# A change to a kernel

A Trainium2 kernel in Tile. Each change is traced through the code before it is run; then its result is given, and at the end why.

## The inputs

From the reference program:

~~~python
D_MODEL = 1024
BATCH = 1
SEQ = 512
DEPTH = 2
CHUNK = 64
HEAD_DIM = 64
N_HEADS_ATTN = 8
N_IDX_HEADS = 4
IDX_DIM = 64
TOPK_MAX = 256
Q_BLOCK = 64
N_HEADS_RET = 4
N_HEADS_MLSTM = 4
CONV_WIDTH = 4
ROPE_THETA = 10000.0
N_EXPERTS = 16
N_GROUPS = 4
EXPERTS_PER_GROUP = N_EXPERTS // N_GROUPS
TOP_K_EXPERTS = 2
D_FF_EXPERT = 256
LN_EPS = 1e-5
MIX_ATTN = N_HEADS_ATTN * HEAD_DIM
MIX_RET = N_HEADS_RET * HEAD_DIM
MIX_MLSTM = N_HEADS_MLSTM * HEAD_DIM
D_MIX = MIX_ATTN + MIX_RET + MIX_MLSTM
DEEPNORM_ALPHA = (2.0 * DEPTH) ** 0.25
DEEPNORM_BETA = (8.0 * DEPTH) ** -0.25
SPLIT_SIZES = (
    MIX_ATTN, MIX_ATTN, MIX_ATTN,
    N_IDX_HEADS * IDX_DIM, IDX_DIM, N_IDX_HEADS,
    MIX_RET, MIX_RET, MIX_RET, MIX_RET,
    MIX_MLSTM, MIX_MLSTM, MIX_MLSTM, MIX_MLSTM,
    N_HEADS_MLSTM, N_HEADS_MLSTM,
)
IN_PROJ_WIDTH = sum(SPLIT_SIZES)
SPLIT_OFFSETS = tuple(int(v) for v in np.cumsum((0,) + SPLIT_SIZES)[:-1])
SPLIT_POINTS = SPLIT_OFFSETS[1:]
B_CONV = 4
def setup_inputs(seed=0):
    out = dict(first_inputs(seed))
    for name, value in second_inputs(seed + 1).items():
        if name != "x":
            out[name + "_2"] = value
    return out
def setup_inputs(seed=0):
    import zlib
    import numpy as np
    out = dict(_drawn_inputs(seed))
    spreads = {}
    factors = {'i_bias': 48.627,
     'conv_b': 4.725,
     'rwkv_w1_2': 5.692,
     'rwkv_w2_2': 5.326,
     'rwkv_k_k_2': 3.105,
     'rwkv_ln_g_2': 3.053,
     'rwkv_ln_b_2': 6.87,
     'attn_q_g_2': 8.0,
     'attn_k_g_2': 8.0}
    for name, (base, spread) in spreads.items():
        noise = np.random.default_rng([zlib.crc32(name.encode()), seed]).standard_normal(out[name].shape)
        drawn = base * np.exp(spread * noise) if base else spread * noise
        out[name] = jnp.asarray(drawn.astype(out[name].dtype))
    for name, factor in factors.items():
        out[name] = (out[name] * factor).astype(out[name].dtype)
    return out
~~~

## The kernel

This version passes the check below. Parts that the changes do not touch are left out, as marked.

~~~python
import numpy as np
from contextlib import ExitStack, contextmanager
import concourse.bass as bass
import concourse.bacc as bacc
import concourse.tile as tile
from concourse import mybir
from concourse.bass_utils import run_bass_kernel_spmd
F32 = mybir.dt.float32
F32R = mybir.dt.float32r
I32 = mybir.dt.int32
U32 = mybir.dt.uint32
AF = mybir.ActivationFunctionType
OP = mybir.AluOpType
AX = mybir.AxisListType
PSUM = bass.MemoryType.PSUM
D = 1024
S = 512
# ... lines 18 to 22 left out
MXP = dict(g=2, s=4, t=2)
MXW = (22, 0)
WRAW = 3
MOEW = (3, 4)
BLK = 96
ODP = dict(g=3, s=3, t=2)
ODL = dict(lanes=2, every=2, room=2)
MXL = dict(lanes=3, every=1, room=1)
MIX_ORDER = (("r", 0), ("r", 1), ("a", 0), ("a", 1), ("m", 0), ("a", 2), ("m", 1), ("a", 3))
def wtiles(w, c=128):
    k, n = w.shape
# ... lines 34 to 36 left out
def constants():
# ... lines 38 to 40 left out
    c["ropesign"] = np.where(np.arange(128) // 32 % 2 == 0, f(-1.0), f(1.0))[:, None].astype(f)
# ... lines 42 to 48 left out
    tab = np.where((x - ki)[None] >= 0, tab, 0.0)
# ... lines 50 to 54 left out
    c["causneg"] = np.where(s[:, None] > s[None, :], f(NEG), f(0.0)).astype(f)
# ... lines 56 to 64 left out
    c["neginc"] = np.where(row <= t64, f(0.0), f(NEG)).astype(f)
# ... lines 66 to 80 left out
def layout(i):
# ... lines 82 to 85 left out
    a["pos"] = np.ascontiguousarray(i["positions"])
# ... lines 87 to 147 left out
    a["w_moe"] = wm
# ... lines 149 to 153 left out
class Net:
    def __init__(self, tc, I, ctx):
        self.tc, self.nc, self.I = tc, tc.nc, I
        self.ctx = ctx
        self.const = ctx.enter_context(tc.tile_pool(name="const", bufs=1))
        self.small = ctx.enter_context(tc.tile_pool(name="small", bufs=2))
        self.lnp = ctx.enter_context(tc.tile_pool(name="lnp", bufs=1))
        self.wp = ctx.enter_context(tc.tile_pool(name="wp", bufs=1))
# ... lines 162 to 173 left out
        nc.vector.memset(self.lnh[:, 0:1], float(-0.5 * np.log(128.0) - np.log(2.0)))
        nc.vector.memset(self.lnh[:, 1:2], float(-np.log(2.0)))
        dram = ctx.enter_context(tc.tile_pool(name="dram", bufs=1, space=bass.MemoryType.DRAM))
        self.hbuf = [dram.tile([S, D], F32, name=f"hbuf{l}") for l in range(2)]
        self.obuf = [dram.tile([128, S], F32, name=f"obuf{k}") for k in range(8)]
        self.xbuf = [dram.tile([D, S], F32, name=f"xbuf{n}") for n in range(3)]
        self.xres = dram.tile([D, S], F32, name="xres")
        self.gbuf = dram.tile([2, 4, S], F32, name="gbuf")
        self.ybuf = [dram.tile([2 * S, D], F32, name=f"ybuf{l}") for l in range(2)]
    def uid(self):
        self.n = getattr(self, "n", 0) + 1
        return self.n
    def tmp(self, bufs=8):
        return self.small.tile([128, S], F32, name="tmp", tag="tmp", bufs=bufs)
    def load(self, name, shape, ap=None, pool=None, eng=None):
        t = (pool or self.const).tile(shape, F32, name=f"c_{name}_{self.uid()}")
        (eng or self.nc.gpsimd).dma_start(t, self.I[name] if ap is None else ap)
        return t
    @contextmanager
    def psum(self, **banks):
        if getattr(self, "ps", None) is not None:
            self.ps_ctx.__exit__(None, None, None)
        old = getattr(self, "banks", None)
        def begin(b):
            self.banks = b
            self.ps_ctx = self.tc.tile_pool(name="ps", bufs=1, space=PSUM)
            self.ps = self.ps_ctx.__enter__()
        begin(banks)
        yield
        self.ps_ctx.__exit__(None, None, None)
        self.ps = None
        if old is not None:
            begin(old)
# ... lines 207 to 216 stand in the diff
        nc.scalar.activation(hi, raw, AF.Copy)
        lo = (pool or self.wp).tile(list(raw.shape), F32R, name="wlo", tag="wlo", bufs=bufs[1])
        nc.vector.tensor_tensor(lo, raw, hi.bitcast(F32), op=OP.subtract)
        return hi, lo
    def split(self, pool, src, name, shape):
        hi = pool.tile(shape, F32R, name=name + "hi")
        lo = pool.tile(shape, F32R, name=name + "lo")
        self.nc.scalar.activation(hi, src, AF.Copy)
        self.nc.vector.tensor_tensor(lo, src, hi.bitcast(F32), op=OP.subtract)
        return hi, lo
    def mm3(self, p, w, x, nk=8):
        nc = self.nc
        whi, wlo = w
        xhi, xlo = x
        for k in range(nk):
            for n, (a, b) in enumerate(((whi, xhi), (whi, xlo), (wlo, xhi))):
                nc.tensor.matmul(p, a[:, k, :], b[:, k, :], start=(k == 0 and n == 0), stop=(k == nk - 1 and n == 2))
    def gemm(self, wap, x, nk=8, n=1024):
        w = self.weights(wap, n, nk)
        p = self.pt("g")
        self.mm3(p, w, x, nk)
        return p
    def rope_tables(self):
        nc, I = self.nc, self.I
        with self.tc.tile_pool(name="rope", bufs=1) as tp:
            pos = tp.tile([128, S], I32, name="pos")
            nc.gpsimd.dma_start(pos, I["pos"].to_broadcast([128, S]))
            inv = self.load("invfreq", [128, 1], pool=tp)
            posf = tp.tile([128, S], F32, name="posf")
            nc.vector.tensor_copy(posf, pos)
            ang = tp.tile([128, S], F32, name="ang")
            nc.vector.tensor_scalar(ang, posf, inv, None, op0=OP.mult)
            MAGIC = 12582912.0
            n = tp.tile([128, S], F32, name="n")
            nc.vector.tensor_scalar(n, ang, float(1.0 / (2 * np.pi)), MAGIC, op0=OP.mult, op1=OP.add)
            nc.vector.tensor_scalar(n, n, MAGIC, None, op0=OP.subtract)
# ... lines 253 to 259 left out
            self.sin = self.first.tile([128, S], F32, name="sin")
            self.cos = self.first.tile([128, S], F32, name="cos")
# ... lines 262 to 268 left out
    def ada_begin(self):
        nc, I = self.nc, self.I
        self.cact = self.first.tile([128, D], F32, name="cact")
        nc.sync.dma_start(self.cact, I["c"].to_broadcast([128, D]))
        nc.scalar.activation(self.cact, self.cact, AF.Silu)
        self.mods = [self.first.tile([128, 48], F32, name=f"mod{l}") for l in range(2)]
        bias = [self.load("b_ada", [128, 48], I["b_ada"][l], pool=self.first) for l in range(2)]
# ... lines 276 to 279 left out
    def ada(self, pool, l, m, eng, bufs):
        raw = pool.tile([128, D], F32, name="adaw", tag="adaw", bufs=bufs)
        eng.dma_start(raw, self.I["w_ada"][l, m])
        self.nc.vector.tensor_tensor_reduce(raw, raw, self.cact, 1.0, self.bias[l][:, m:m + 1], op0=OP.mult, op1=OP.add,
                                            accum_out=self.mods[l][:, m:m + 1])
    def affine_split(self, pool, X, scale, shift, tag="h"):
        nc = self.nc
        hi = pool.tile([128, 8, S], F32R, name=tag + "hi", tag="acthi")
        lo = pool.tile([128, 8, S], F32R, name=tag + "lo", tag="actlo")
        for k in range(8):
            t = self.tmp()
            nc.vector.tensor_scalar(t, X[:, k, :], scale[:, k:k + 1], shift[:, k:k + 1], op0=OP.mult, op1=OP.add)
            nc.scalar.activation(hi[:, k, :], t, AF.Copy)
            nc.vector.tensor_tensor(lo[:, k, :], t, hi[:, k, :].bitcast(F32), op=OP.subtract)
        return hi, lo
# ... lines 295 to 307 left out
    def attend(self, t, q, k, v, bias, scale, out):
# ... lines 309 to 313 left out
        nm = self.small.tile([128, 2], F32, name="nm", bufs=4)
# ... lines 315 to 326 left out
    def attention(self, u, bias, scale):
# ... lines 328 to 331 left out
        on = self.w2().rearrange("p (t d) -> p t d", t=4)
        for hh in range(2):
            b = slice(64 * hh, 64 * hh + 64)
# ... lines 335 to 343 left out
    def weave(self, feeder, cores, lanes, every, room, side=iter(())):
        live, tick = [None] * lanes, 0
# ... lines 346 to 356 left out
        for _ in side:
            pass
    def mixers(self, l, h, res, gain, columns=(), debug=None):
        nc, I, tc = self.nc, self.I, self.tc
        small = self.small
        W = lambda j: self.gemm(I["w_in"][l, j], h)
        with ExitStack() as st:
# ... lines 364 to 377 left out
            r4 = slice(64, 68)
# ... lines 379 to 382 left out
            def index(u):
                for t in (3, 2, 1):
# ... lines 385 to 396 left out
                    for r in range(16):
                        m8 = small.tile([128, 8], F32, name="m8")
# ... lines 399 to 404 left out
            def gates(mix):
# ... lines 406 to 410 left out
                nc.vector.scalar_tensor_tensor(lf[r4], mix[r4], 0.0, t1[r4], op0=OP.min, op1=OP.subtract)
# ... lines 412 to 414 left out
                nc.vector.tensor_tensor(mix[r4], t1[r4], B[r4], op=OP.subtract)
# ... lines 416 to 430 left out
            def att_prep(u):
                m = u["m"]
                for n in ("k", "q"):
                    t = self.w2()
                    self.rope(W({"k": 3, "q": 7}[n] + m), t)
# ... lines 436 to 438 left out
                natural(W(11 + m), v)
# ... lines 440 to 445 left out
            def ret_prep(u):
                m = u["m"]
                for n, j in (("k", 17), ("q", 15)):
                    t = self.w2()
                    self.rope(W(j + m), t)
# ... lines 451 to 453 left out
                natural(W(19 + m), v)
                u["v"] = v
                yield
                p = W(21 + m)
# ... lines 458 to 463 left out
            def ret_core(u):
                q, k, v = u["q"], u["k"], u["v"]
                yr = self.w2().rearrange("p (i d) -> p i d", i=4)
                for hh in range(2):
                    b = slice(64 * hh, 64 * hh + 64)
# ... lines 469 to 492 left out
            def ml_prep(u):
                m = u["m"]
                for n, j in (("q", m), ("k", 2 + m)):
                    o = self.w2()
                    self.conv_silu(W(23 + j), cw, j, o, cb)
# ... lines 498 to 501 left out
                p = W(27 + m)
# ... lines 503 to 510 left out
                nc.scalar.activation(t1, W(29 + m), AF.Tanh, scale=0.5)
# ... lines 512 to 518 left out
            def ml_core(u):
                q, k, mv, mo = u["q"], u["k"], u["v"], u["o"]
                yn = A.tile([128, 4, 2, 65], F32, name="yn", tag="yn", bufs=1)
                for h2 in range(2):
                    hh = 2 * u["m"] + h2
                    b = slice(64 * h2, 64 * h2 + 64)
# ... lines 525 to 527 left out
                    for j in range(4):
                        dm = small.tile([128, 128], F32, name="dm")
# ... lines 530 to 551 left out
                den = small.tile([128, 4, 2], F32, name="den")
# ... lines 553 to 570 left out
            def feed():
                u = {"iq": [self.w2() for _ in range(2)], "ik": self.w2()}
                mix = self.w2()
                p = W(2)
# ... lines 575 to 577 left out
                for m in range(2):
                    self.rope(W(m), u["iq"][m])
# ... lines 580 to 595 left out
    def out_partial(self, w, units, nk, res, gain, debug=None):
        nc = self.nc
        while not all("done" in u for u in units if u["out"] < nk):
            yield
        self.o = self.pair("ohi", "olo")
        for k in range(nk):
# ... lines 602 to 604 left out
        for m in range(8):
# ... lines 606 to 609 left out
            p = self.gemm(w[m, :, 0:nk], tuple(x[:, 0:nk] for x in self.o), nk, 128 * nk)
# ... lines 611 to 616 left out
    def out_rest(self, units, nk, debug=None):
        for k in range(nk, 8):
            self.split_out(self.o, k, debug)
    def out_last(self, w, nk):
        n = 8 - nk
        per = 8 // n
        for m in range(8):
            if m % per == 0:
                ww = self.weights(w[m:m + per, :, nk:].rearrange("m p k c -> p m (k c)"), 1024, per)
            p = self.pt("g")
            self.mm3(p, tuple(x[:, m % per].rearrange("p (k c) -> p k c", k=n) for x in ww), tuple(x[:, nk:] for x in self.o), n)
            yield p
    def split_out(self, o, k, debug=None):
# ... lines 630 to 635 left out
        nc.vector.tensor_tensor(o[1][:, k, :], t, o[0][:, k, :].bitcast(F32), op=OP.subtract)
# ... lines 637 to 651 left out
    def open_group(self, p):
        n = p.shape[-1]
# ... lines 654 to 669 left out
    def center(self, X, m, st):
        self.nc.vector.tensor_tensor(X[:, m, :], X[:, m, :], st["mean"], op=OP.subtract)
        self.sumsq(st, X[:, m, :], m, True)
    def rstd(self, st, eps):
        v = self.small.tile([128, 4], F32, name="ln_v")
# ... lines 675 to 684 left out
    def fold(self, gain, bias, scale, shift, name):
        nc = self.nc
        a = self.small.tile([128, 8], F32, name=name + "_a")
        b = self.small.tile([128, 8], F32, name=name + "_b")
        nc.vector.tensor_tensor(a, gain, scale, op=OP.mult)
        nc.vector.tensor_tensor(b, bias, scale, op=OP.mult)
        nc.vector.tensor_tensor(b, b, shift, op=OP.add)
        return a, b
    def moe_consts(self):
        nc = self.nc
        F = self.first
        self.wr = self.load("w_router", [128, 8, 16], pool=F)
        self.br = self.load("b_router", [128, 16], self.I["b_router"].to_broadcast([128, 16]), pool=F)
        self.iota = self.load("iota", [128, 128], pool=F)
        self.before = self.load("before", [128, 128], pool=F)
        self.tokid = self.load("tokid", [128, 4, 16], pool=F)
        self.order = self.load("order", [128, 16], pool=F)
    def router(self, fa, fb):
        nc = self.nc
        w = self.lnp.tile([128, 8, 16], F32, name="wrf", tag="wrf")
        nc.vector.tensor_tensor(w, self.wr, fa[:, :, None].to_broadcast([128, 8, 16]), op=OP.mult)
        p = self.pt("t")
        nc.tensor.matmul(p[:, 0:128], self.mean, w.rearrange("p k e -> p (k e)"), start=True, stop=True)
        for m in range(8):
            nc.tensor.matmul(p[:, 128:144], fb[:, m:m + 1].to_broadcast([128, 128]), self.wr[:, m, :], start=(m == 0), stop=(m == 7))
        mu = self.small.tile([128, 16], F32, name="wmean")
        nc.vector.tensor_reduce(mu, p[:, 0:128].rearrange("p (k e) -> p e k", k=8), axis=AX.X, op=OP.add)
        nc.vector.tensor_tensor(w, w, mu[:, None, :].to_broadcast([128, 8, 16]), op=OP.subtract)
        cb = self.small.tile([128, 16], F32, name="cb")
        nc.vector.tensor_copy(cb, p[:, 128:144])
        diag = [self.tmp() for _ in range(2)]
        for m in range(8):
            nc.vector.tensor_scalar(diag[m // 4][:, (m % 4) * 128:(m % 4) * 128 + 128], self.ident, fa[:, m:m + 1], None, op0=OP.mult)
        fbr = [self.tmp() for _ in range(2)]
        for q in range(2):
            nc.scalar.activation(fbr[q], self.spread(fb[:, 4 * q:4 * q + 4]), AF.Copy)
        return w, cb, diag, fbr
    def logits(self, st, X, m, w):
        if m == 0:
            st["logits"] = self.pt("t")[0:16, :]
        self.nc.tensor.matmul(st["logits"], w[:, m, :], X[:, m, :], start=(m == 0), stop=(m == 7))
    def moe(self, l, X, st, diag, fbr, cb, lng, lnb, mod, st2, ctxpool):
        nc, I, tc, small = self.nc, self.I, self.tc, self.small
        act = ctxpool
        hbuf = self.hbuf[l]
        ybuf = self.ybuf[l]
# ... lines 731 to 736 stand in the diff
            for i in range(4):
                nc.tensor.transpose(pl[:, 16 * i:16 * i + 16], lT[:, i * 128:(i + 1) * 128], self.ident[0:16, 0:16])
            hn = act.tile([128, 4, 1024], F32, name="hn", tag="actlo")
            for m in range(8):
                self.center(X, m, st)
                p = self.pt("t")
                for i in range(4):
                    nc.tensor.matmul(p[:, i * 128:(i + 1) * 128], X[:, m, i * 128:(i + 1) * 128],
# ... lines 745 to 755 stand in the diff
            nc.vector.tensor_tensor(sc, sc, cb[:, None, :].to_broadcast([128, 4, 16]), op=OP.add)
            nc.scalar.activation(sc, sc, AF.Sigmoid)
            bi = T("bi")
            nc.vector.tensor_tensor(bi, sc, self.br[:, None, :].to_broadcast([128, 4, 16]), op=OP.add)
            b2 = bi.rearrange("p i (x two) -> p (i x) two", two=2)
            A, B = T("A", (128, 32)), T("B", (128, 32))
            nc.vector.tensor_tensor(A, b2[:, :, 0], b2[:, :, 1], op=OP.max)
            nc.vector.tensor_tensor(B, b2[:, :, 0], b2[:, :, 1], op=OP.min)
            A2 = A.rearrange("p (x two) -> p x two", two=2)
            B2 = B.rearrange("p (x two) -> p x two", two=2)
            m1, m2, u = T("m1", (128, 16)), T("m2", (128, 16)), T("u", (128, 16))
            nc.vector.tensor_tensor(m1, A2[:, :, 0], A2[:, :, 1], op=OP.max)
            nc.vector.tensor_tensor(m2, A2[:, :, 0], A2[:, :, 1], op=OP.min)
            nc.vector.tensor_tensor(u, B2[:, :, 0], B2[:, :, 1], op=OP.max)
            nc.vector.tensor_tensor(m2, m2, u, op=OP.max)
            nc.vector.tensor_tensor(m1, m1, m2, op=OP.add)
            def first_max(v, n, name):
                mx = T(name + "m", (128, 4))
                oh = T(name, (128, 4, n))
                od = self.order[:, None, :n].to_broadcast([128, 4, n])
                nc.vector.tensor_reduce(mx, v, axis=AX.X, op=OP.max)
                nc.vector.tensor_tensor(oh, v, mx[:, :, None].to_broadcast([128, 4, n]), op=OP.is_equal)
                nc.vector.tensor_tensor(oh, oh, od, op=OP.mult)
                nc.vector.tensor_reduce(mx, oh, axis=AX.X, op=OP.max)
                nc.vector.tensor_tensor(oh, od, mx[:, :, None].to_broadcast([128, 4, n]), op=OP.is_equal)
                return oh
            og = first_max(m1.rearrange("p (i g) -> p i g", i=4), 4, "og")
            ex = T("ex", (128, 16, 4))
            nc.vector.tensor_scalar(ex, og.rearrange("p i g -> p (i g)")[:, :, None].to_broadcast([128, 16, 4]),
                                    1.0e30, -1.0e30, op0=OP.mult, op1=OP.add)
            ex16 = ex.rearrange("p (i g) e -> p i (g e)", i=4)
            bm = T("bm")
            nc.vector.tensor_tensor(bm, bi, ex16, op=OP.add)
            o1 = first_max(bm, 16, "o1")
            nc.vector.scalar_tensor_tensor(bm, o1, -2.0e30, bm, op0=OP.mult, op1=OP.add)
            o2 = first_max(bm, 16, "o2")
            sel = T("sel")
            nc.vector.tensor_tensor(sel, o1, o2, op=OP.add)
            info = T("info", (128, 4, 16, 3))
            w = T("w")
            nc.vector.tensor_tensor(w, sc, sel, op=OP.mult)
            ws = T("ws", (128, 4))
            nc.vector.tensor_reduce(ws, w, axis=AX.X, op=OP.add)
            nc.vector.reciprocal(ws, ws)
            nc.vector.tensor_tensor(info[:, :, :, 2], w, ws[:, :, None].to_broadcast([128, 4, 16]), op=OP.mult)
            nc.vector.tensor_copy(info[:, :, :, 0], self.tokid)
            nc.vector.scalar_tensor_tensor(info[:, :, :, 1], o2, float(S), self.tokid, op0=OP.mult, op1=OP.add)
            pb = self.pt("s")
            self_flat = sel.rearrange("p i e -> p (i e)")
            nc.tensor.matmul(pb[:, 0:64], self.before, self_flat, start=True, stop=True)
            nc.tensor.matmul(pb[:, 64:128], self.ones[:, 0:128], self_flat, start=True, stop=True)
            pos = T("pos")
            tot = T("tot")
            nc.vector.tensor_copy(pos, pb[:, 0:64].rearrange("p (i e) -> p i e", i=4))
            nc.vector.tensor_copy(tot, pb[:, 64:128].rearrange("p (i e) -> p i e", i=4))
            for i in range(1, 4):
                nc.vector.tensor_tensor(pos[:, i, :], pos[:, i, :], tot[:, i - 1, :], op=OP.add)
                nc.vector.tensor_tensor(tot[:, i, :], tot[:, i, :], tot[:, i - 1, :], op=OP.add)
            nc.vector.scalar_tensor_tensor(pos, pos, 1.0, sel, op0=OP.add, op1=OP.mult)
            nc.vector.tensor_scalar(pos, pos, -1.0, None, op0=OP.add)
            most = T("most", (128, 1))
# ... lines 817 to 834 stand in the diff
                                             bounds_check=S - 1, oob_is_err=False)
                return {"ids": ids, "gw": gw, "x": x}
            def turn(u):
                x = u["x"]
                xhi = P.tile([128, 8, BLK], F32R, name="xhi", tag="xhi", bufs=2)
                xlo = P.tile([128, 8, BLK], F32R, name="xlo", tag="xlo", bufs=2)
                for q in range(2):
                    p = self.pt("t")
                    for k in range(4):
                        nc.tensor.transpose(p[:, k * BLK:(k + 1) * BLK], x[:, (4 * q + k) * 128:(4 * q + k + 1) * 128],
                                            self.ident[0:BLK, 0:BLK])
                    c = slice(4 * q, 4 * q + 4)
                    pr = p[:, 0:4 * BLK].rearrange("p (k t) -> p k t", k=4)
                    nc.scalar.activation(xhi[:, c, :], pr, AF.Copy)
                    nc.vector.tensor_tensor(xlo[:, c, :], pr, xhi[:, c, :].bitcast(F32), op=OP.subtract)
                u["xT"] = xhi, xlo
            def up(u, wunit):
                xhi, xlo = u["xT"]
                pg = self.pt("g")[0:BLK]
                for half in range(2):
                    c = slice(256 * half, 256 * half + 256)
                    for q in range(2):
                        whi, wlo = wunit(2 * half + q)
                        for k in range(4):
                            for n, (a, b) in enumerate(((xhi, whi), (xlo, whi), (xhi, wlo))):
                                nc.tensor.matmul(pg[:, c], a[:, 4 * q + k, :], b[:, k * 256:(k + 1) * 256],
                                                 start=(q == 0 and k == 0 and n == 0), stop=(q == 1 and k == 3 and n == 2))
                gs = P.tile([BLK, 256], F32, name="gs", tag="gs", bufs=2)
                nc.scalar.activation(gs, pg[:, 0:256], AF.Silu)
                nc.vector.scalar_tensor_tensor(gs, pg[:, 256:512], u["gw"], gs, op0=OP.mult, op1=OP.mult)
                u["gs"] = gs
            def flip(u):
                gs = u["gs"]
                p = self.pt("t")
                for k in range(2):
                    nc.tensor.transpose(p[:, k * BLK:(k + 1) * BLK], gs[:, k * 128:(k + 1) * 128], self.ident[0:BLK, 0:BLK])
                ghi = P.tile([128, 2 * BLK], F32R, name="ghi", tag="ghi", bufs=2)
                glo = P.tile([128, 2 * BLK], F32R, name="glo", tag="glo", bufs=2)
                nc.scalar.activation(ghi, p[:, 0:2 * BLK], AF.Copy)
                nc.vector.tensor_tensor(glo, p[:, 0:2 * BLK], ghi.bitcast(F32), op=OP.subtract)
                u["g"] = ghi, glo
            def down(u, wunit):
                ghi, glo = u["g"]
                py = [self.pt("g")[0:BLK], self.pt("g")[0:BLK]]
                for k in range(2):
                    whi, wlo = wunit(4 + k)
                    c = slice(BLK * k, BLK * k + BLK)
                    for n, (a, b) in enumerate(((ghi, whi), (glo, whi), (ghi, wlo))):
                        for z in range(2):
                            nc.tensor.matmul(py[z], a[:, c], b[:, 512 * z:512 * z + 512],
                                             start=(k == 0 and n == 0), stop=(k == 1 and n == 2))
                y = P.tile([BLK, 1024], F32, name="y", tag="y", bufs=2)
                nc.scalar.activation(y[:, 0:512], py[0], AF.Copy)
# ... lines 888 to 893 stand in the diff
                    pe = P.tile([128, 4], F32, name="pe")
                    nc.vector.tensor_copy(pe, pos[:, :, bass.ds(e, 1)].rearrange("p i e -> p (i e)"))
                    ie = P.tile([128, 4, 3], F32, name="ie")
# ... lines 897 to 923 stand in the diff
                    rb = self.spread(v, "s")
                    for m in range(8):
# ... lines 926 to 932 stand in the diff
                for n in range(2):
                    nc.sync.dma_start(t[:, n], ybuf.rearrange("(c i p) n -> c p i n", p=128, c=2)[n, :, :, 256 * q:256 * q + 256])
                nc.vector.tensor_tensor(t[:, 0], t[:, 0], t[:, 1], op=OP.add)
                for m in (2 * q, 2 * q + 1):
                    p = self.pt("t")
# ... lines 938 to 945 stand in the diff
        rb = self.spread(self.rstd(st, 1e-6))
        hi, lo = self.pair(tag + "hi", tag + "lo")
        for k in range(8):
            t = self.tmp()
            nc.vector.scalar_tensor_tensor(t, X[:, k, :], g[:, k:k + 1], rb, op0=OP.mult, op1=OP.mult)
            nc.scalar.activation(hi[:, k, :], t, AF.Copy)
            nc.vector.tensor_tensor(lo[:, k, :], t, hi[:, k, :].bitcast(F32), op=OP.subtract)
        return hi, lo
    def split_rows(self, t, k, hl):
        nc = self.nc
        nc.scalar.activation(hl[0][:, k, :], t, AF.Copy)
# ... lines 957 to 973 stand in the diff
        tl = lambda: self.w2().rearrange("p (c t) -> p c t", c=8)
        eye = self.masks[:, 8, :]
        def each(out, a, b):
            for x in range(8):
                for r in (slice(0, 64), slice(64, 128)):
                    nc.tensor.matmul(out[r, x, :], a[r, x, :], eye[r] if b is None else b[r, x, :], start=True, stop=True)
        def bank():
            return self.pt("s").rearrange("p (c t) -> p c t", c=8)
        Sv = tl()
        nc.vector.tensor_tensor(Sv, NT, bc(self.masks[:, 0, :]), op=OP.mult)
        nc.vector.tensor_tensor(Sv, Sv, bc(eye), op=OP.add)
        p = bank()
        each(p, Sv, None)
        Tv = tl()
        nc.scalar.activation(Tv, p, AF.Copy)
        yield
        for n in range(1, 6):
            off = tl()
            nc.vector.tensor_tensor(off, NT, bc(self.masks[:, n, :]), op=OP.mult)
            p = bank()
            each(p, off, Tv)
            Y = off
            nc.vector.tensor_tensor(Y, p, bc(eye), op=OP.add)
            yield
            if n < 5:
                p2 = bank()
                each(p2, Sv, Y)
                Tv = tl()
                nc.scalar.activation(Tv, p2, AF.Copy)
            p = bank()
            each(p, Y, Sv)
            Sv = tl()
            nc.scalar.activation(Sv, p, AF.Copy)
# ... lines 1007 to 1030 left out
        nc, I, tc = self.nc, self.I, self.tc
# ... lines 1032 to 1061 left out
    def lora(self):
        nc, I, h = self.nc, self.I, self.h
        mu = self.rw["mu"]
        for n in range(2):
            raw = self.wp.tile([128, 8, 128], F32, name="wraw", tag="wraw", bufs=WRAW)
            nc.sync.dma_start(raw, I["lora_w"][n])
            wb = self.wp.tile([128, 8, 128], F32, name="wraw", tag="wraw", bufs=WRAW)
            for q, c in ((0, slice(0, 64)), (1, slice(64, 128))) if n == 0 else ((2, slice(0, 128)),):
                nc.vector.tensor_tensor(wb[:, :, c], raw[:, :, c], mu[:, q, :, None].to_broadcast([128, 8, c.stop - c.start]),
                                        op=OP.mult)
            nc.vector.tensor_tensor(raw, raw, wb, op=OP.subtract)
            pb = self.pt("g")
            self.mm3(pb, self.halves(wb), h)
# ... lines 1075 to 1078 left out
            self.mm3(pa, self.halves(raw), h)
# ... lines 1080 to 1097 left out
    def rwkv_prep(self, u):
# ... lines 1099 to 1103 left out
        c = slice(128 * m, 128 * m + 128)
        AT = self.w4().rearrange("p (z t) -> p z t", z=2)
        mixed = []
        for n in range(3):
# ... lines 1108 to 1112 left out
            nc.vector.tensor_tensor(o, xs[:, 0:S], xs[:, 1:], op=OP.subtract)
# ... lines 1114 to 1150 left out
        nc.vector.tensor_tensor(e, cs, sg, op=OP.subtract)
# ... lines 1152 to 1156 left out
        eL = self.small.tile([128, 8], F32, name="rw_eL", bufs=4)
# ... lines 1158 to 1165 left out
    def rwkv_core(self, u):
# ... lines 1167 to 1170 left out
        c = slice(128 * m, 128 * m + 128)
        halves = (slice(0, 64), slice(64, 128))
        v3 = lambda x: x.rearrange("p (c t) -> p c t", c=8)
        N = lambda: self.w2().rearrange("p (j h t) -> p j h t", j=4, h=2)
        flat = lambda x: x.rearrange("p j h t -> p (j h) t")
        def scores(x, ma, mr):
            for hh in range(2):
                pv = self.pt("s").rearrange("p (j z t) -> p j z t", j=4, z=2)
                for ch in range(8):
                    cc = slice(64 * ch, 64 * ch + 64)
                    nc.tensor.matmul(pv[halves[ch % 2], ch // 2], x[halves[hh], cc], AT[halves[hh], :, cc], start=True, stop=True)
# ... lines 1182 to 1189 left out
        def each(out, pairs, c2s=(0, 1)):
            for j in range(4):
                for hh in range(2):
                    for c2 in c2s:
                        q = halves[c2]
# ... lines 1195 to 1201 left out
        iv = self.invert(flat(NT), inv)
# ... lines 1203 to 1225 left out
        each(lambda j, hh, c2: p[halves[c2], j, hh], [(ka, vn)])
# ... lines 1227 to 1233 left out
        for q in range(2):
            p = self.pt("s").rearrange("p (j h z) -> p j h z", j=2, h=2)
            for j in range(2):
                for hh in range(2):
                    for c2 in range(2):
                        rr = halves[c2]
# ... lines 1240 to 1244 left out
        He, GT, QT = flat(kn), flat(bn), flat(NT)
        pc = [self.pt("s").rearrange("p (z j d) -> p z j d", z=2, j=4) for _ in range(2)]
        for c2 in range(2):
            each(lambda j, hh, c2: pc[c2][halves[hh], 0, j], [(bn, U0), (kn, vn)], (c2,))
            each(lambda j, hh, c2: pc[c2][halves[hh], 1, j], [(Wn, bn)], (c2,))
# ... lines 1250 to 1255 left out
        def chain(ch):
            pz = self.pt("s")
            for hh in range(2):
                rr = halves[hh]
# ... lines 1260 to 1263 left out
        for c2 in range(2):
            p = self.pt("s")[:, :256].rearrange("p (j d) -> p j d", j=4)
            each(lambda j, hh, c2: p[halves[hh], j], [(Wn, br)], (c2,))
# ... lines 1267 to 1270 left out
        each(lambda j, hh, c2: p[halves[c2], j, hh], [(kr, vn), (br, U0)])
        y = flat(ka)
        nc.scalar.activation(y, flat(p), AF.Copy)
# ... lines 1274 to 1282 left out
        for hh in range(2):
            pz = self.pt("s")[:, :256].rearrange("p (j d) -> p j d", j=4)
            for ch in range(8):
                if ch:
                    nc.tensor.matmul(pz[halves[ch % 2], ch // 2], QT[halves[hh], ch, :], Z[halves[hh], ch, :],
# ... lines 1288 to 1302 left out
    def head_norm2(self, y, eps, factor=1.0):
        nc = self.nc
        s = self.small.tile([128, 8], F32, name="hn_s")
        nc.vector.tensor_reduce(s, y, axis=AX.X, op=OP.add)
        nc.vector.tensor_scalar(s, s, 1.0 / 64, None, op0=OP.mult)
        nc.vector.tensor_tensor(y, y, s[:, :, None].to_broadcast([128, 8, 64]), op=OP.subtract)
        sq = self.tmp().rearrange("p (g d) -> p g d", g=8)
        nc.scalar.activation(sq, y, AF.Square)
        v = self.small.tile([128, 8], F32, name="hn_v")
# ... lines 1312 to 1316 left out
        nc, I, d = self.nc, self.I, self.gd
# ... lines 1318 to 1327 left out
    def gdn_consts(self, A):
        nc, I, d = self.nc, self.I, self.gd
# ... lines 1330 to 1332 left out
        rb, ra = slice(0, 4), slice(32, 36)
# ... lines 1334 to 1374 left out
    def gdn_prep(self, u):
        nc, d, pr = self.nc, self.gd, u["m"]
        v3 = lambda z: z.rearrange("p (c t) -> p c t", c=8)
        KQ = [self.w4().rearrange("p (c z t) -> p c z t", c=8, z=2) for _ in range(2)]
# ... lines 1379 to 1412 left out
    def gdn_core(self, u):
        nc, d, pr = self.nc, self.gd, u["m"]
        rb, ra = slice(0, 4), slice(32, 36)
        G, gl, psel, ng = d["G"], d["gl"], d["psel"], d["ng"]
        KQ, VP = u["KQ"], u["VP"]
        halves = (slice(0, 64), slice(64, 128))
# ... lines 1419 to 1425 left out
        sc = self.small.tile([128, 4, 8], F32, name="gd_sc")
# ... lines 1427 to 1431 left out
        nc.vector.tensor_tensor(E, v3(pg), nat[:, 1, :, None].to_broadcast([128, 8, 64]), op=OP.subtract)
# ... lines 1433 to 1438 left out
        for q in range(2):
            c4 = slice(4 * q, 4 * q + 4)
            p = self.pt("s")
            pv = p.rearrange("p (c z t) -> p c z t", c=4, z=2)
            for cc in range(4):
                for hh in range(2):
                    nc.tensor.matmul(pv[halves[hh], cc], KQ[hh][:, 4 * q + cc, 0, :], KQ[hh][:, 4 * q + cc], start=True, stop=True)
# ... lines 1446 to 1455 left out
        for q in range(2):
            c4 = slice(4 * q, 4 * q + 4)
            p = self.pt("s")
            pv = p.rearrange("p (c t) -> p c t", c=4)
            for cc in range(4):
                for hh in range(2):
                    nc.tensor.matmul(pv[halves[hh], cc, :], KQ[hh][:, 4 * q + cc, 0, :], self.ident, start=True, stop=True)
# ... lines 1463 to 1478 left out
        for ch in range(8):
            if ch:
                pk = self.pt("s")
                for hh in range(2):
                    nc.tensor.matmul(pk[halves[hh], 0:128], KQ[hh][:, ch, 0, :], St[:, hh, :], start=True, stop=True)
                rhs = quarter()
                nc.vector.scalar_tensor_tensor(rhs, pk[:, 0:128], nb[:, ch:ch + 1], vb[:, ch, :], op0=OP.mult, op1=OP.add)
                for hh in range(2):
                    nc.tensor.matmul(pk[halves[hh], 128:256], KQ[hh][:, ch, 1, :], St[:, hh, :], start=True, stop=True)
# ... lines 1488 to 1493 left out
            for r in halves:
# ... lines 1495 to 1498 left out
            if ch < 7:
                pz = [self.pt("s") for _ in range(2)]
                for hh in range(2):
                    r = halves[hh]
# ... lines 1503 to 1512 left out
            for r in halves:
# ... lines 1514 to 1519 left out
        v = self.small.tile([128, 8], F32, name="gd_v")
# ... lines 1521 to 1542 left out
    def odd(self, h, debug=None):
        nc, I, tc, small = self.nc, self.I, self.tc, self.small
        W = lambda j: self.gemm(I["attn_w"][j], h)
        with ExitStack() as st:
# ... lines 1547 to 1557 left out
            def prep(u):
                m = u["m"]
                rns = []
                for n in range(2):
                    p = W(3 * m + n)
# ... lines 1563 to 1577 left out
                nc.scalar.activation(t1, W(3 * m + 2), AF.Copy)
# ... lines 1579 to 1597 left out
    def ffn(self, i, X, h, st):
        nc, I, tc = self.nc, self.I, self.tc
        with tc.tile_pool(name="ffn", bufs=1) as P:
            v = self.rstd(st, 1e-6)
            nc.vector.tensor_tensor(v, v, v, op=OP.mult)
            r2 = P.tile([128, S], F32, name="r2")
            nc.scalar.activation(r2, self.spread(v), AF.Copy)
            for half in range(2):
                fhi = P.tile([128, 16, S], F32R, name="fhi", tag="fhi")
                flo = P.tile([128, 16, S], F32R, name="flo", tag="flo")
                for j in range(16):
# ... lines 1609 to 1613 left out
                    nc.vector.tensor_tensor(flo[:, j, :], t, fhi[:, j, :].bitcast(F32), op=OP.subtract)
                for m in range(8):
                    p = self.pt("g")
                    for q in range(2):
                        whi, wlo = self.weights(I["mlp_w2"][i, 2 * half + q, m])
# ... lines 1619 to 1625 left out
    def ple(self, i, X, act, st, gains):
        nc, I, tc = self.nc, self.I, self.tc
        with tc.tile_pool(name="ple", bufs=1) as P:
            pT = self.load("pT", [128, 2, S], I["pT"][i], pool=P)
            ps = self.split(P, pT, "pT", [128, 2, S])
            pp = P.tile([128, 8, S], F32, name="pp")
            s2 = {}
            for q in range(2):
                w = self.weights(I["ple_p"][i, :, 4 * q:4 * q + 4].rearrange("p m k c -> p (m k) c"))
                for m in range(4):
                    p = self.pt("g")
                    self.mm3(p, (w[0][:, 2 * m:2 * m + 2], w[1][:, 2 * m:2 * m + 2]), ps, nk=2)
# ... lines 1638 to 1642 left out
            hi = act.tile([128, 8, S], F32R, name="xhi2", tag="acthi")
            lo = act.tile([128, 8, S], F32R, name="xlo2", tag="actlo")
            for k in range(8):
                nc.scalar.activation(hi[:, k, :], X[:, k, :], AF.Copy)
                nc.vector.tensor_tensor(lo[:, k, :], X[:, k, :], hi[:, k, :].bitcast(F32), op=OP.subtract)
            for m in range(8):
                p = self.gemm(I["ple_w"][i, m], (hi, lo))
# ... lines 1650 to 1655 left out
    def forward(self, out):
        tc, I = self.tc, self.I
        self.act = self.ctx.enter_context(tc.tile_pool(name="act", bufs=1))
        self.ng = {(n, l): self.load(f"norm_g", [128, 8], I["norm_g"][l, n], pool=self.lnp) for n in range(3) for l in range(2)}
        with tc.tile_pool(name="first", bufs=1) as self.first:
            h = self.first_block()
        self.second_block(h, out)
    def pair(self, hi, lo):
        return (self.act.tile([128, 8, S], F32R, name=hi, tag="acthi"), self.act.tile([128, 8, S], F32R, name=lo, tag="actlo"))
    def rows(self, t):
        return t.rearrange("(k p) n -> p k n", p=128)
    def first_block(self):
        nc, I, tc, act, vw = self.nc, self.I, self.tc, self.act, self.rows
# ... lines 1669 to 1671 left out
        with tc.tile_pool(name="ada", bufs=1) as PA:
# ... lines 1673 to 1676 left out
        ln = {(n, l): self.load(f"{n}", [128, 8], I[n][l], pool=self.first)
              for n in ("ln_mix_g", "ln_mix_b", "ln_ffn_g", "ln_ffn_b") for l in range(2)}
        with tc.tile_pool(name="X", bufs=1) as PX:
# ... lines 1680 to 1682 left out
        fx = [self.first.tile([128, 8], F32, name=f"fx{n}") for n in range(2)]
# ... lines 1684 to 1688 left out
        for l in range(2):
            mod = mods[l]
            self.mixers(l, h, back[l], mod[:, 16:24], [(l, m) for m in range(16, 48)] + [(1, m) for m in range(16) if l == 0])
            with tc.tile_pool(name="X", bufs=1) as PX:
# ... lines 1693 to 1696 left out
                wr, cb, diag, fbr = self.router(fa, fb)
# ... lines 1698 to 1703 left out
                self.moe(l, X, st, diag, fbr, cb, g, b, mod, st2, act)
# ... lines 1705 to 1726 left out
    def second_block(self, h, out):
        nc, I, tc, act, vw, ng = self.nc, self.I, self.tc, self.act, self.rows, self.ng
        for i in range(2):
            (self.even if i == 0 else self.odd)(h)
            with tc.tile_pool(name="X", bufs=1) as PX:
# ... lines 1732 to 1754 left out
def kernel(**inputs):
    arrays = layout({k: np.asarray(v) for k, v in inputs.items()})
    nc = bacc.Bacc("TRN2", target_bir_lowering=False, num_devices=1)
    I = {k: nc.dram_tensor(k, v.shape, mybir.dt.from_np(v.dtype), kind="ExternalInput").ap() for k, v in arrays.items()}
# ... lines 1759 to 1763 left out
~~~

## The check

Each version is built for the chip and then run in the instruction-level simulator with its race detector on. The run must end, and the outputs must be finite and agree with the reference within bounds. A version can fail by a data race, a semaphore race, a deadlock, NaN or inf, wrong values, a read of memory that it has not written, or a refusal by the build. The simulator fills memory that was never written with NaN and refuses most reads of bytes that still belong to an earlier tile. Tile gives a tile its slot at its first write; tiles of one tag take their slots in the order in which the code first writes them, while other ready work may be reordered; a deadlock over slots is found when the kernel is built.

## Change 1, to the kernel above

~~~diff
--- before.py
+++ after.py
@@ -207,10 +207,11 @@
     def pt(self, tag):
         return self.ps.tile([128, 512], F32, name="ps_" + tag, tag="ps_" + tag, bufs=self.banks[tag])
     def weights(self, ap, n=1024, nk=8, pool=None, bufs=(WRAW, 3)):
-        nc = self.nc
+        return self.halves(self.fetch(ap, n, nk, pool, bufs), pool, bufs)
+    def fetch(self, ap, n=1024, nk=8, pool=None, bufs=(WRAW, 3)):
         raw = (pool or self.wp).tile([128, nk, n // nk], F32, name="wraw", tag="wraw", bufs=bufs[0])
-        nc.sync.dma_start(raw, ap)
-        return self.halves(raw, pool, bufs)
+        self.nc.sync.dma_start(raw, ap)
+        return raw
     def halves(self, raw, pool=None, bufs=(WRAW, 3)):
         nc = self.nc
         hi = (pool or self.wp).tile(list(raw.shape), F32R, name="whi", tag="whi", bufs=bufs[1])
@@ -731,6 +732,18 @@
         with ExitStack() as es:
             P = es.enter_context(tc.tile_pool(name="moe", bufs=1))
             T = lambda n, shape=(128, 4, 16), dt=F32: P.tile(list(shape), dt, name=n)
+            where = lambda u: dict(pool=P, bufs=MOEW) if u < 4 else {}
+            raws, split = {}, {}
+            def W(e, u):
+                if (e, u) not in split:
+                    if (e, u) not in raws:
+                        raws[e, u] = self.fetch(I["w_moe"][l, e, u], **where(u))
+                    split[e, u] = self.flat(self.halves(raws[e, u], **where(u)))
+                return split[e, u]
+            for u in range(4):
+                W(0, u)
+            for e, u in ((0, 4), (0, 5), (1, 0), (1, 1), (1, 2)):
+                raws[e, u] = self.fetch(I["w_moe"][l, e, u], **where(u))
             lT = self.tmp()[0:16]
             nc.scalar.activation(lT, st["logits"], AF.Copy)
             pl = self.pt("g")[:, 0:64]
@@ -745,11 +758,6 @@
                                      diag[m // 4][:, (m % 4) * 128:(m % 4) * 128 + 128], start=True, stop=True)
                 nc.scalar.activation(hn[:, :, m * 128:(m + 1) * 128], p.rearrange("p (i c) -> p i c", i=4), AF.Copy)
             v = self.rstd(st, 1e-5)
-            for i in range(4):
-                for q in range(2):
-                    c = slice(512 * q, 512 * q + 512)
-                    nc.vector.scalar_tensor_tensor(hn[:, i, c], hn[:, i, c], v[:, i:i + 1], fbr[q], op0=OP.mult, op1=OP.add)
-                nc.sync.dma_start(hbuf[128 * i:128 * i + 128], hn[:, i, :])
             sc = T("sc")
             nc.vector.tensor_tensor(sc, pl.rearrange("p (i e) -> p i e", i=4), v[:, :, None].to_broadcast([128, 4, 16]),
                                     op=OP.mult)
@@ -817,18 +825,23 @@
             nc.vector.tensor_reduce(most, tot[:, 3, :], axis=AX.X, op=OP.max)
             flag = T("flag", (128, 1), I32)
             nc.vector.tensor_copy(flag, most)
+            for i in range(4):
+                for q in range(2):
+                    c = slice(512 * q, 512 * q + 512)
+                    nc.vector.scalar_tensor_tensor(hn[:, i, c], hn[:, i, c], v[:, i:i + 1], fbr[q], op0=OP.mult, op1=OP.add)
+                nc.sync.dma_start(hbuf[128 * i:128 * i + 128], hn[:, i, :])
             xg = [P.tile([BLK, 1024], F32, name=f"xg{n}") for n in range(3)]
             for t in xg:
                 nc.gpsimd.memset(t, 0.0)
-            def collect(pos_e, info_e, x, shift):
+            def collect(pos_e, info_e, x, shift, o=""):
                 pi = self.pt("s")
                 for i in range(4):
                     oh = P.tile([128, BLK], F32, name="oh", tag="oh", bufs=4)
                     nc.vector.tensor_scalar(oh, self.iota[:, 0:BLK], float(shift), pos_e[:, i:i + 1], op0=OP.add, op1=OP.is_equal)
                     nc.tensor.matmul(pi[0:BLK, 0:3], oh, info_e[:, i, :], start=(i == 0), stop=(i == 3))
-                ids = P.tile([BLK, 2], U32, name="ids", tag="ids", bufs=4)
+                ids = P.tile([BLK, 2], U32, name="ids", tag="ids" + o, bufs=5)
                 nc.vector.tensor_scalar(ids, pi[0:BLK, 0:2], float(FAR), None, op0=OP.add)
-                gw = P.tile([BLK, 1], F32, name="gw", tag="gw", bufs=4)
+                gw = P.tile([BLK, 1], F32, name="gw", tag="gw" + o, bufs=5)
                 nc.vector.tensor_copy(gw, pi[0:BLK, 2:3])
                 nc.gpsimd.indirect_dma_start(out=x, out_offset=None, in_=hbuf,
                                              in_offset=bass.IndirectOffsetOnAxis(ap=ids[:, 0:1], axis=0),
@@ -888,6 +901,9 @@
                 nc.scalar.activation(y[:, 512:1024], py[1], AF.Copy)
                 nc.gpsimd.indirect_dma_start(out=ybuf, out_offset=bass.IndirectOffsetOnAxis(ap=u["ids"][:, 1:2], axis=0),
                                              in_=y, in_offset=None, bounds_check=2 * S - 1, oob_is_err=False)
+            U = [None] * 16
+            first = lambda e: collect(pos[:, :, e], info[:, :, e, :], xg[e % 3], 0)
+            U[0], U[1], U[2] = first(0), first(1), first(2)
             many = nc.values_load(flag[0:1, 0:1], min_val=0, max_val=S)
             with tc.If(many > BLK):
                 with tc.For_i(0, 16, 1) as e:
@@ -897,27 +913,23 @@
                     nc.vector.tensor_copy(ie, info[:, :, bass.ds(e, 1), :].rearrange("p i e c -> p i (e c)"))
                     wu = lambda u: self.weights1(I["w_moe"][l, bass.ds(e, 1), u].rearrange("e p n -> (e p) n"))
                     for b in range(1, -(-S // BLK)):
-                        u = collect(pe, ie, xg[0], BLK * b)
+                        u = collect(pe, ie, hn[0:BLK, 0, :], BLK * b, "2")
                         turn(u)
                         up(u, wu)
                         flip(u)
                         down(u, wu)
-            U = [None] * 16
-            W = lambda e: (lambda u: self.weights1(I["w_moe"][l, e, u], P if u < 4 else None, MOEW if u < 4 else (WRAW, 3)))
-            first = lambda e: collect(pos[:, :, e], info[:, :, e, :], xg[e % 3], 0)
-            U[0], U[1] = first(0), first(1)
             turn(U[0])
             for e in range(16):
-                up(U[e], W(e))
+                up(U[e], lambda u: W(e, u))
                 if e:
                     flip(U[e - 1])
-                if e < 14:
-                    U[e + 2] = first(e + 2)
+                if e < 13:
+                    U[e + 3] = first(e + 3)
                 if e < 15:
                     turn(U[e + 1])
                 if e:
-                    down(U[e - 1], W(e - 1))
-                if e == 0:
+                    down(U[e - 1], lambda u: W(e - 1, u))
+                if e == 1:
                     fx = [small.tile([128, 8], F32, name=f"fx{n}") for n in range(2)]
                     nc.vector.tensor_scalar(fx[0], lng, ALPHA, None, op0=OP.mult)
                     nc.vector.tensor_scalar(fx[1], lnb, ALPHA, None, op0=OP.mult)
@@ -926,7 +938,7 @@
                         nc.vector.scalar_tensor_tensor(X[:, m, :], X[:, m, :], fx[0][:, m:m + 1], rb, op0=OP.mult, op1=OP.mult)
                         nc.scalar.activation(X[:, m, :], X[:, m, :], AF.Identity, bias=fx[1][:, m:m + 1])
             flip(U[15])
-            down(U[15], W(15))
+            down(U[15], lambda u: W(15, u))
         with tc.tile_pool(name="comb", bufs=1) as P:
             for q in range(4):
                 t = P.tile([128, 2, 4, 256], F32, name=f"yn{q}")
@@ -938,8 +950,10 @@
                     c = slice(128 * (m % 2), 128 * (m % 2) + 128)
                     self.transposes(p, lambda i: t[:, 0, i, c])
                     self.residual(X, m, p, mod[:, 40:48], X[:, m, :], st2, True)
-    def weights1(self, ap, pool=None, bufs=(WRAW, 3)):
-        hi, lo = self.weights(ap, pool=pool, bufs=bufs)
+    def weights1(self, ap):
+        return self.flat(self.weights(ap))
+    def flat(self, w):
+        hi, lo = w
         return hi.rearrange("p k n -> p (k n)"), lo.rearrange("p k n -> p (k n)")
     def rms_split(self, X, g, st, tag="n"):
         nc = self.nc
@@ -957,17 +971,15 @@
         nc.vector.tensor_tensor(hl[1][:, k, :], t, hl[0][:, k, :].bitcast(F32), op=OP.subtract)
     def rsqrt(self, v):
         nc = self.nc
-        n = v.shape[1]
-        y = self.small.tile([128, 64], F32, name="rsq_y")[:, :n]
-        t = self.small.tile([128, 64], F32, name="rsq_t")[:, :n]
+        y = self.small.tile([128, 64], F32, name="rsq_y")[:, :v.shape[1]]
+        t = self.small.tile([128, 64], F32, name="rsq_t")[:, :v.shape[1]]
         yi = y.bitcast(I32)
         nc.vector.tensor_scalar(yi, v.bitcast(I32), 1, None, op0=OP.arith_shift_right)
         nc.vector.tensor_scalar(yi, yi, -1.0, float(0x5F3759DF), op0=OP.mult, op1=OP.add)
-        for _ in range(3):
+        for n in range(3):
             nc.vector.tensor_tensor(t, y, y, op=OP.mult)
             nc.vector.scalar_tensor_tensor(t, t, -0.5, v, op0=OP.mult, op1=OP.mult)
-            nc.vector.scalar_tensor_tensor(y, t, 1.5, y, op0=OP.add, op1=OP.mult)
-        nc.vector.tensor_copy(v, y)
+            nc.vector.scalar_tensor_tensor(y if n < 2 else v, t, 1.5, y, op0=OP.add, op1=OP.mult)
     def invert(self, NT, out):
         nc = self.nc
         bc = lambda t: t[:, None, :].to_broadcast([128, 8, 64])
~~~

### Trace

1. Hunks in order.
- `weights` is split into `fetch` (tag `wraw`, DMA) and `halves` (tags `whi`, `wlo`).
- `moe` head: a caching `W(e, u)`. `W(0, 0..3)` is fetched and split in pool `P` with `MOEW = (3, 4)`. Raw prefetch of (0,4), (0,5) goes to `wp`, and (1,0), (1,1), (1,2) to `P`.
- The `hn` scale and the `hbuf` store are removed after `rstd`.
- The same block reappears after `flag`. `collect` gains a tag suffix `o`; `ids` and `gw` go to `bufs=5`.
- `first(0..2)` moves before the `tc.If`.
- The If body gathers into `hn[0:BLK, 0, :]` with tags `ids2`, `gw2`. The main loop looks ahead `e + 3`. The `X` rescale moves to `e == 1`.
- The last `down` uses the cached `W`.
- `weights1` drops its pool arguments; `flat` is new.
- `rsqrt`: the last Newton step writes `v`, and the copy goes.

2. `fetch`/`halves`. The instructions and arguments match the old `weights`. `where(u)` gives `pool`, `bufs` by keyword, and both signatures accept them. `flat` yields [128, 1024], as `weights1` did.

3. Slots of pool `P`, tags `wraw` (3) and `whi`/`wlo` (4). Do the tiles held across the If block a write inside it?
- `wraw` in P: W(0,0..3) raws are each read by `halves` at once. (0,3) takes the slot that (0,0) frees. Then (1,0), (1,1), (1,2) fill all 3 slots and wait for `halves` in `up(U[1])`.
- `whi`/`wlo` in P: W(0,0..3) fill 4 of 4, and are read in `up(U[0])`, after the If.
- Inside the If, `wu` calls `weights1(ap)`, which calls `weights(ap)` with `pool=None`, so everything goes to `self.wp`. No P weight tag is written there.
- Main loop: `up(U[0])` frees the 4 hi/lo slots. `up(U[1])` splits (1,0), which frees a raw slot for the fetch of (1,3). From e=2 to e=15 each unit is fetch then split, in order.
No cycle forms in P.

4. Slots of `wp`, tag `wraw`, `WRAW = 3`. (0,4) and (0,5) are written before the If and read only in `down(U[0])` at trip e=1, so two slots stay held. The If needs `wraw` for `wu(0..3)` in `up` and `wu(4..5)` in `down`. One slot is free. Each raw is read by `nc.scalar.activation(hi, raw, AF.Copy)` and `tensor_tensor(lo, raw, ...)`, both in the same body, then released. The next fetch waits on that release, and the release needs a `whi` slot in `wp` (3, none held from outside), freed by matmuls earlier in program order. The body serializes through one slot and still advances. After the If, `halves` of (0,4) and (0,5) precedes the fetch of (1,4) at e=2. Fetches of earlier phases into `wp` are all split by `halves` before `moe` as far as printed.

5. PSUM and the small tags across the If. `first(0..2)` takes `pt("s")`, and `pi` is read at once into `ids` and `gw`, so no bank is held. `pl` (`pt("g")`) is consumed by `sc` before. `oh` is read by its matmul straight away. `ids`/`gw` of U0..U2 hold 3 of 5 slots, and the If writes `ids2`/`gw2`, so it never asks for those. The name `ids` is unchanged while the tag differs; both names already repeated across calls under explicit tags.

6. Main-loop `ids` count. At trip e, `first(e + 3)` is traced before `down(U[e - 1])`, which reads `u["ids"][:, 1:2]`. Live: U[e-1], U[e], U[e+1], U[e+2], U[e+3], which is 5.
- e=0: U0..U3, 4 live.
- e=1: U0..U4, 5 live; `down(U0)` then frees one.
- e=2: U5 needs U0's slot, freed at e=1.
- e=12: U15 is the last, with U11..U15 live.
`bufs=5` fits exactly. `gw` is read in `up`, so it frees earlier.

7. `xg[e % 3]` with lookahead 3. Does `first(e + 3)` overwrite `xg[e % 3]` before `turn(U[e])` reads it? `turn(U[0])` stands before the loop, and `turn(U[e + 1])` is traced in trip e. At e=0, `first(3)` writes `xg[0]` after `turn(U[0])`. At e=1, `first(4)` writes `xg[1]` after `turn(U[1])` of trip 0. At e=12, `first(15)` writes `xg[0]` after `turn(U[12])` of trip 11. Each overwrite follows its reader in trace order, and Tile's WAR tracking on the tile orders them. `xg[0..2]` carry U0..U2 through the If untouched, since the body no longer names `xg[0]`.

8. Gather target `hn[0:BLK, 0, :]`. Its shape is [96, 1024] fp32, contiguous per partition, equal to an `xg` tile. Rows skipped by `bounds_check=S - 1, oob_is_err=False` keep old bytes. Those bytes were written for all 128 partitions by `activation(hn[:, :, m*128:...])` for m=0..7 and then by the scale, so they are finite. The previous reader `dma_start(hbuf[0:128], hn[:, 0, :])` is traced before the If, and the gather itself reads `hbuf`, so it follows that store. Slack rows are scattered with out-of-range ids and dropped, as with reused `xg` rows. The `hn` tile now lives through the If; no `actlo` tile is written in `turn`, `up`, `flip` or `down`, which use `xlo`, `glo`. With 1024 assignments over 16 experts the mean load is 64, so whether `most > 96` holds depends on the data; both paths were traced.

9. Moved `hn` scale. It reads `v`, `fbr`, `hn`. `v` is unchanged between. `fbr` and `diag` are `tmp` tiles (8 slots); `lT` adds one, and the routing block uses `T(...)`, not `tmp`. The store to `hbuf` still precedes the first gather in `first(0)`. `sc` reads `pl`, `v` and `cb`, not `hn`.

10. `X` rescale at `e == 1`. It uses `v`, `spread(v, "s")` and `X`. `X` is read by nothing in the expert loop; `comb` reads it afterwards. The `s` bank is held over the 8 rows and freed within the trip. `v` has tag `ln_v` with 2 slots, and no `rstd` call is printed inside the loop.

11. `ybuf` scatter order is unchanged: If blocks first, then the main loop, on disjoint rows per token and choice.

12. `rsqrt`. The loop variable `n` does not shadow the width, as slices use `v.shape[1]`. At n=2, `t = -0.5*y*y*v` reads `v`, then `v = (t + 1.5)*y` writes it. This is the value the copy delivered. The output does not alias an input of that instruction. The callers' `v` already received a vector write.

13. Space. `ids2`, `gw2` and the extra slots add a few hundred bytes per partition. The P weight tags keep their sizes, 7+4 slots of 4 KiB as before. The total cannot be formed.

14. Weighing. No certain fault was found. The riskiest new point is the pair of `wp` `wraw` tiles held across the If, which leaves one slot; it closes because `weights` frees each raw through `halves` inside the body. How the builder budgets slots over `For_i` within `If` is not printed, which leaves some deadlock risk. The next is the gather into `hn`, closed by the full earlier write of `hn`. The forecast is a pass.

Verdict before the run: it passes the check (chance of passing: 72 in 100).

### Result

The version deadlocked.

~~~text
DeadlockException: Deadlock detected!
Tile whi_4543 (needed by I-4544, InstActivation from kernel.py::218) is waiting for a slot of tag 'whi' (without tag= or offset=, a tile's tag is its name) of pool 'moe' (bufs=4); all of that tag's slots are held by whi_3351, whi_3357, whi_3363, whi_3369.
Tile wraw_4591 (needed by I-4592, InstDMACopy from kernel.py::213) is waiting for a slot of tag 'wraw' (without tag= or offset=, a tile's tag is its name) of pool 'moe' (bufs=3); all of that tag's slots are held by wraw_3377, wraw_3379, wraw_3381.
Tile wraw_3720 (needed by I-3666, BassTileConditionalBlock from kernel.py::908) is waiting for a slot of tag 'wraw' (without tag= or offset=, a tile's tag is its name) of pool 'wp' (bufs=3); only 2 of that tag's slots are held (by wraw_3373, wraw_3375), but this control-flow block can't start until as many are free as its body uses.
If the tiles on a line above must be live at the same time, raise bufs= for their tag or give some of them another tag.
  line 1772, in kernel: with tile.TileContext(nc) as tc:
~~~

## Trying a fix

The last tile line names the root: `wraw_3720`, needed by the conditional block I-3666, wants a `wraw` slot of pool `wp` (bufs=3), while `wraw_3373` and `wraw_3375` hold two. Those are the raws of (0, 4) and (0, 5), which the prefetch loop sends to `wp` and `down(U[0])` reads only after the block. The body rotates six `wraw` tiles over all three slots and cannot start with one free, contrary to step 4. The `moe` lines follow from this: `whi_3351` to `whi_3369` wait for `up(U[0])`, and `wraw_3377` to `wraw_3381` for the splits in `up(U[1])`, both behind the block. A repair can leave `wp` free at the block. Fetching the two raws just after it does so without extra space; the `moe` prefetches can stay, since the body uses no such tag.

~~~diff
--- before.py
+++ after.py
@@ -743,5 +743,5 @@
             for u in range(4):
                 W(0, u)
-            for e, u in ((0, 4), (0, 5), (1, 0), (1, 1), (1, 2)):
+            for e, u in ((1, 0), (1, 1), (1, 2)):
                 raws[e, u] = self.fetch(I["w_moe"][l, e, u], **where(u))
             lT = self.tmp()[0:16]
@@ -919,4 +919,6 @@
                         flip(u)
                         down(u, wu)
+            for u in (4, 5):
+                raws[0, u] = self.fetch(I["w_moe"][l, 0, u], **where(u))
             turn(U[0])
             for e in range(16):
~~~

With no `wp` raw held, the block gets its three `wraw` slots; then `up(U[0])` frees the four `whi` slots of `moe` and the splits of (1, 0) to (1, 2) free its raws. After the block two of three `wp` slots hold (0, 4) and (0, 5) until `down(U[0])`, before (1, 4) is asked for. No space is added. What remains is a hidden second fault, such as the space total or the gather into `hn`; both look less likely than a pass. Chance of passing: 85 in 100.

The patched version passed the check.

The run confirms that the block starts once (0, 4) and (0, 5) no longer hold `wp` slots. It was simulated, not run on a chip. The patch cures the fault and gives up only the early place of those two fetches, which stood ahead of the routing, the first gathers and the block; the (1, 0) to (1, 2) prefetches stay. "six `wraw` tiles" counts one pass over `b`; five passes make 30. No other printed place needs mending.

## Why change 1 failed

The deciding rule comes from the message: the conditional block "can't start until as many are free as its body uses". Free slots are counted before the block starts, not one at a time as in straight-line code, so here the two `wraw` tiles that are held at the block and read only behind it cannot be released in time. In the earlier passing kernel the body used `wp` too, but each raw was split right after its fetch, so none was held at the `tc.If`.

On a chip. The build stops while the instructions are being ordered, so no program exists and nothing reaches a chip.

The trace in hindsight. Step 4 reached the right place with the right count, two of three `wraw` slots held, and closed it wrongly: "The body serializes through one slot and still advances." That is the reasoning for straight-line code, and the block needs its slots free on entry.

The new tags `"ids" + o` and `"gw" + o` kept body tags apart from tiles held across the If. Steps 3 and 5 applied that test; `wraw` in `wp` was the one weight tag that failed it.

Step 14 repeated the error of step 4 when it said of the two held tiles that "it closes". It admitted that the budgeting of slots "is not printed" and still forecast a pass, resting the verdict on unchecked builder behaviour. The other counts hold on recount: 5 live `ids`, and 3+4+4 = 11 weight slots in `P`. The patched version kept both, and the gather into `hn`, and passed. The trace named no second fault, and the run showed none.

To carry over. When a change hoists a prefetch above a `tc.If` and its reader stays below, list every pool tag that the body allocates and count the slots of it that hoisted tiles hold. A held slot does no harm if as many as the body uses are still free on entry; with fewer, the block here could not start, so one free slot is no proof of progress.
